# A change to a kernel

A Trainium2 kernel in Tile for eight cores. Each change is traced through the code before it is run; then its result is given, and at the end why.

## The inputs

From the reference program:

~~~python
D_MODEL = 1024
BATCH = 1
SEQ = 512
DEPTH = 1
DEC_BATCH = 1
DEC_SEQ = 512
PAST_LEN = 128
MIX_W = D_MODEL
POOL_W = MIX_W // 2
POOL_WINDOWS = (2, 4, 8, 16)
N_POOL_GROUPS = len(POOL_WINDOWS)
POOL_GC = POOL_W // N_POOL_GROUPS
N_HEADS = 8
QK_NOPE = 64
QK_ROPE = 32
QK_DIM = QK_NOPE + QK_ROPE
V_DIM = 64
ATT_W = N_HEADS * V_DIM
Q_LORA = 384
KV_LORA = 256
ROPE_BASE = 10000.0
Q_BLOCK = 128
ATTN_SCALE = 1.0 / math.sqrt(QK_DIM)
IN_W = POOL_W + Q_LORA + KV_LORA + QK_ROPE
D_FF = int(math.ceil(D_MODEL * 8 / 3 / 256) * 256)
PLE_DIM = 256
EPS = 1e-6
kernel_name = "hybrid_pool_mla_encoder"
_drawn_inputs = setup_float32
def setup_float32(seed: int = 0) -> dict:
    key = jax.random.key(0)
    ks = jax.random.split(key, 24)
    f = jnp.float32
    def nrm(k, shape, fan_in):
        return jax.random.normal(k, shape, f) * (fan_in ** -0.5)
    def gain(k, shape):
        return 1.0 + 0.1 * jax.random.normal(k, shape, f)
    L = DEPTH
    return {
        "x_prompt": jax.random.normal(ks[0], (BATCH, SEQ, D_MODEL), f),
        "x_sample": jax.random.normal(ks[1], (DEC_BATCH, DEC_SEQ, D_MODEL), f),
        "p_prompt": jax.random.normal(ks[2], (DEPTH, BATCH, SEQ, PLE_DIM), f),
        "p_sample": jax.random.normal(ks[3], (DEPTH, DEC_BATCH, DEC_SEQ, PLE_DIM), f),
        "ln1": gain(ks[4], (L, D_MODEL)),
        "w_in": nrm(ks[5], (L, D_MODEL, IN_W), D_MODEL),
        "w_pool": nrm(ks[6], (L, N_POOL_GROUPS, POOL_GC, POOL_GC), POOL_GC),
        "pool_scale": gain(ks[7], (L, POOL_W)),
        "q_a_norm": gain(ks[8], (L, Q_LORA)),
        "w_qb": nrm(ks[9], (L, Q_LORA, N_HEADS * QK_DIM), Q_LORA),
        "kv_a_norm": gain(ks[10], (L, KV_LORA)),
        "w_kvb": nrm(ks[11], (L, KV_LORA, N_HEADS * (QK_NOPE + V_DIM)), KV_LORA),
        "q_norm": gain(ks[12], (L, QK_DIM)),
        "k_norm": gain(ks[13], (L, QK_DIM)),
        "w_o": nrm(ks[14], (L, MIX_W, D_MODEL), MIX_W),
        "ln2": gain(ks[15], (L, D_MODEL)),
        "w_gate": nrm(ks[16], (L, D_MODEL, D_FF), D_MODEL),
        "w_up": nrm(ks[17], (L, D_MODEL, D_FF), D_MODEL),
        "w_down": nrm(ks[18], (L, D_FF, D_MODEL), D_FF),
        "ple_norm": gain(ks[19], (L, D_MODEL)),
        "w_ple_gate": nrm(ks[20], (L, D_MODEL, D_MODEL), D_MODEL),
        "w_ple_proj": nrm(ks[21], (L, PLE_DIM, D_MODEL), PLE_DIM),
    }
def setup_float32(seed=0):
    import zlib
    import numpy as np
    out = dict(_drawn_inputs(seed))
    spreads = {}
    factors = {'q_a_norm': 8.0,
     'kv_a_norm': 6.068,
     'q_norm': 8.0,
     'k_norm': 8.0,
     'ple_norm': 19.616,
     'pool_scale': 3.946,
     'ln2': 2.917}
    for name, (base, spread) in spreads.items():
        noise = np.random.default_rng([zlib.crc32(name.encode()), seed]).standard_normal(out[name].shape)
        drawn = base * np.exp(spread * noise) if base else spread * noise
        out[name] = __import__('jax').numpy.asarray(drawn.astype(out[name].dtype))
    for name, factor in factors.items():
        out[name] = (out[name] * factor).astype(out[name].dtype)
    return out
def setup_inputs():
    return {k: jnp.asarray(v).astype(jnp.bfloat16) for k, v in setup_float32(0).items()}
~~~

## The kernel

This version passes the check below. Parts that the changes do not touch are left out, as marked.

~~~python
import math
import numpy as np
import concourse.bass as bass
import concourse.tile as tile
from concourse import mybir
from concourse.libnrt import (
    PhysicalAddress,
    get_dma_mask_from_physical,
    logical_to_physical_core_id,
)
BF = mybir.dt.bfloat16
HF = mybir.dt.float16
F32 = mybir.dt.float32
AF = mybir.ActivationFunctionType
OP = mybir.AluOpType
AX = mybir.AxisListType
ET = mybir.EngineType
D = 1024
FH = 1408
NF = FH // 128
EPS = 1e-6
SCALE = 1.0 / math.sqrt(96.0)
SEQ = 512
WINDOWS = (2, 4, 8, 16)
# ... lines 25 to 59 left out
def _peer(arm, rank):
    lg = arm.logical - arm.logical % 8 + rank
    ph = logical_to_physical_core_id(lg, arm.node_id_4, trn_type="TRN2")
    pa = PhysicalAddress.from_phys(ph)
    return pa, get_dma_mask_from_physical(arm.pa.phys, ph)
def kernel(tc: tile.TileContext, ins: dict, outs: list) -> None:
# ... lines 66 to 73 left out
    with (
        tc.sbuf_pool(name="sb", bufs=1) as sb,
        tc.tile_pool(name="wk", bufs=2) as wk,
        tc.tile_pool(name="psa", bufs=1, space=bass.MemoryType.PSUM) as psa,
        tc.tile_pool(name="psb", bufs=7, space=bass.MemoryType.PSUM) as psb,
        tc.manual_schedule(),
    ):
        T = lambda shape, dt, name: sb.tile(shape, dt, name=name)
        def sm(name, shape=(128, 512), dt=F32):
            return psb.tile(list(shape), dt, name=name, tag="sm")
        ident = T([128, 128], BF, "ident")
# ... lines 85 to 91 left out
        w_in = sb.tile([128, 8, 1184], BF, name="w_in", tag="w_in")
# ... lines 93 to 95 left out
        w_o = sb.tile([128, 8, D], BF, name="w_o", tag="w_o")
        w_g = T([128, 8, FH], BF, "w_g")
        w_u = T([128, 8, FH], BF, "w_u")
        w_pp = T([128, 2, D], BF, "w_pp")
        gqr = T([128, 2, 32], BF, "gqr")
        kT = T([97, 8, 128], HF, "kT")
        kT_o = T([97, 3, 8, 128], HF, "kT_o")
        va = T([128, 8, 65], BF, "va")
        va_o = T([128, 3, 8, 65], BF, "va_o")
        u = T([128, 512], BF, "u")
        edge = T([128, 512], BF, "edge")
        u2T = T([128, 8, 128], BF, "u2T")
        u2T_o = T([128, 8, 128], BF, "u2T_o")
        R = T([128, 128], F32, "R")
        R_o = T([128, 128], F32, "R_o")
        part = T([128, D], BF, "part")
        part_o = T([128, D], BF, "part_o")
        res = T([128, D], BF, "res")
        g_all = T([128, 8, D], BF, "g_all")
# ... lines 115 to 123 left out
        G = T([96, 1], F32, "G")
        nc.vector.memset(G[:], 1.0)
        nc.vector.memset(kT_o[96:97], 1.0)
        scratch = psa.tile([128, 512], F32, name="scratch")
        def warm(n, cols=512):
            for _ in range(n):
                nc.tensor.matmul(scratch[:, :cols], lhsT=zero[:, 0:128], rhs=zero[:, :cols], start=True, stop=True)
        with tc.collective(
            replica_groups=[list(range(8))],
            shared_outs=[kT_o[0:96], va_o[:], edge[0:32], u2T_o[:], R_o[:], part_o[:], g_all[:]],
            sems=14,
        ) as cc:
            SYNC = mybir.DependencyInfo(mybir.DependencyClass.Sync, mybir.DependencyReason.DATA)
            stream = []
            def load(dst, src, depth=4):
                i = nc.sync.dma_start(out=dst, in_=src)
                if len(stream) >= depth:
                    tc.add_manual_dep(i.ins, stream[-depth].name, SYNC, reason="weight stream")
                stream.append(i.ins)
# ... lines 143 to 181 left out
            for i in range(2):
                load(w_pp[:, i : i + 1], w_pp_v[:, i : i + 1], 3)
            for i in range(8):
                load(w_o[:, i : i + 1], w_o_v[:, i : i + 1], 3)
            w_g_v = ins["w_gate"][0].rearrange("(c p) n -> p c n", p=128)
            w_u_v = ins["w_up"][0].rearrange("(c p) n -> p c n", p=128)
            for a in range(0, FH, 256):
                b = min(a + 256, FH)
                for wt, wv in ((w_g, w_g_v), (w_u, w_u_v)):
                    for h in range(0, 8, 4):
                        load(wt[:, h : h + 4, a:b], wv[:, h : h + 4, a:b], 3)
            w_d = sb.tile([128, NF, D], BF, name="w_d", tag="w_in")
            w_d_v = ins["w_down"][0].rearrange("(c p) n -> p c n", p=128)
            for f in range(NF):
                load(w_d[:, f : f + 1], w_d_v[:, f : f + 1])
            w_pg = sb.tile([128, 8, D], BF, name="w_pg", tag="w_o")
            w_pg_v = ins["w_ple_gate"][0].rearrange("(c p) n -> p c n", p=128)
            for i in range(8):
                load(w_pg[:, i : i + 1], w_pg_v[:, i : i + 1])
            nc.scalar.preload_act_table_set("natural_log_exp_and_others")
            ones = T([128, 128], F32, "ones")
            nc.gpsimd.memset(ones[:], 1.0)
# ... lines 204 to 208 left out
            nc.vector.tensor_copy(out=ident_h[:], in_=ident[:])
            ident_f = T([128, 128], F32, "ident_f")
            nc.gpsimd.tensor_copy(out=ident_f[:], in_=ident[:])
            def rstd(ss, n, name):
                l = T([128, 1], F32, name + "_l")
                o = T([128, 1], F32, name)
                m = T([128, 1], F32, name + "_m")
                nc.scalar.activation(out=l[:], in_=ss, func=AF.Ln, scale=1.0 / n, bias=eps[:])
                nc.scalar.activation(out=o[:], in_=l[:], func=AF.Exp, scale=-0.5)
                nc.gpsimd.tensor_scalar(out=m[:], in0=l[:], scalar1=-0.5, scalar2=None, op0=OP.mult)
                return o, m
            def sumsq(src, n, name, scale=1.0):
                junk = wk.tile([128, n], BF, name=name + "_j", tag="junk")
                ss = T([128, 1], F32, name + "_ss")
                nc.scalar.activation(out=junk[:], in_=src, func=AF.Square, scale=scale, accum_out=ss[:])
                return ss
# ... lines 225 to 229 left out
            def gains_a():
                nc.tensor.transpose(gps[:, :8], ga[:8, :], ident[:8, :8])
                nc.vector.tensor_copy(out=gT[0][:, :8], in_=gps[:, :8])
            xT = T([128, 8, 128], HF, "xT")
            def evac_gain(dst, ps, nm, a, b):
                g = gcols(nm, a, b).unsqueeze(2).broadcast_to([128, b - a, 128])
                nc.vector.tensor_tensor(out=dst[:, a:b, :], in0=ps, in1=g, op=OP.mult)
# ... lines 237 to 244 left out
            evac_gain(xT, xps[0][:], "ln1", 0, 4)
            evac_gain(xT, xps[1][:, 0:2], "ln1", 4, 6)
            ssx = sumsq(x[:], D, "x")
            r1, _ = rstd(ssx[:], D, "r1")
            for c in (6, 7):
                nc.scalar.activation(out=xT[:, c, :], in_=xps[2][:, c - 6, :], func=AF.Copy, scale=gcol("ln1", c))
            def win(ps, cols, cs):
                a, b = cols
                for c in cs:
                    nc.tensor.matmul(ps[:, : b - a], lhsT=xT[:, c, :], rhs=w_in[:, c, a:b], start=c == 0, stop=c == 7)
            def scaled(ps, n, name):
                cn = T([128, n], HF, name + "_n")
                nc.vector.tensor_scalar(out=cn[:], in0=ps[:, :n], scalar1=r1[:], scalar2=None, op0=OP.mult)
                return cn
            def latent_T(cn, n, name, gain):
                k = n // 128
                tp = sm(f"{name}_t", (128, 4, 128), HF)
                for c in range(k):
                    nc.tensor.transpose(tp[:, c, :], cn[:, c * 128 : (c + 1) * 128], ident_h[:])
                cT = T([128, k, 128], HF, name + "_T")
                evac_gain(cT, tp[:, :k], gain, 0, k)
                return cT
            warm(3, 256)
            KV, Q, PL = (896, 1184), (512, 896), (0, 512)
# ... lines 269 to 290 left out
                    )
            kvh = [kvp[j][:].rearrange("p (h d) -> p h d", d=128) for j in range(2)]
            win(zq, Q, (4, 5, 6, 7))
            tabs = []
            for i in range(2):
                tb = T([128, 2, 32], F32, f"tab{i}")
                nc.gpsimd.tensor_tensor(
                    out=tb[:], in0=rope_t[:], in1=gqr[:, i, :].unsqueeze(1).broadcast_to([128, 2, 32]), op=OP.mult
                )
                tabs.append(tb)
            tabq, tabk = tabs
            ktmp = T([128, 2, 32], F32, "ktmp")
            nc.gpsimd.tensor_tensor(out=ktmp[:], in0=kr[:].unsqueeze(1).broadcast_to([128, 2, 32]), in1=tabk[:], op=OP.mult)
            krope = T([128, 2, 16], F32, "krope")
            nc.gpsimd.tensor_tensor(out=krope[:], in0=ktmp[:, :, 0:16], in1=ktmp[:, :, 16:32], op=OP.add)
            kbias = T([128, 1], F32, "kbias")
            nc.gpsimd.tensor_scalar(out=kbias[:], in0=sskr[:], scalar1=EPS, scalar2=None, op0=OP.add)
            def headsq(srcs, d, name, scale):
                out = []
                sqs = []
                for j, src in enumerate(srcs):
                    sq = wk.tile([128, 4, 96], BF, name=f"{name}_sq{j}", tag="hsq")
# ... lines 313 to 335 left out
            def k_half(j):
                hs = slice(4 * j, 4 * j + 4)
                rks, rko = rk[j]
                nc.gpsimd.tensor_tensor(
                    out=k_sb[:, hs, 64:96], in0=krf, in1=rko[:].unsqueeze(2).broadcast_to([128, 4, 32]), op=OP.mult
                )
                nc.vector.tensor_tensor(
                    out=k_sb[:, hs, 0:64], in0=kvh[j][:, :, 0:64], in1=rks[:].unsqueeze(2).broadcast_to([128, 4, 64]), op=OP.mult
                )
            def heads_T(j, src, name):
                ps = sm(f"{name}{j}", (96, 4, 128), HF)
                for h in range(4):
                    nc.tensor.transpose(ps[:, h, :], src[:, 4 * j + h, :], ident_h[:])
                return ps
            k_half(0)
            cqT = latent_T(cqn, 384, "cq", "q_a_norm")
            k_half(1)
            ssq_ = sumsq(zq[:, :384], 384, "cq", scale=r1[:])
            rsq, mq = rstd(ssq_[:], 384, "rsq")
            for j in range(2):
                nc.scalar.activation(out=va[:, 4 * j : 4 * j + 4, 0:64], in_=kvh[j][:, :, 64:128], func=AF.Copy, scale=rskv[:])
            kt0 = heads_T(0, k_sb, "kTp")
            nc.vector.tensor_copy(out=kT[0:96, 0:4, :], in_=kt0[:])
            gps3 = sm("gpsc", (128, 32), BF)
            nc.tensor.transpose(gps3[:, :at], gb[:at, :], ident[:at, :at])
            qp = [sm(f"qp{j}") for j in range(2)]
            def queries(j):
                for c in range(3):
                    nc.tensor.matmul(
                        qp[j][:, 0:384], lhsT=cqT[:, c, :], rhs=w_qb[:, c, 384 * j : 384 * j + 384], start=c == 0, stop=c == 2
                    )
            queries(0)
            kt1 = heads_T(1, k_sb, "kTp")
            nc.vector.tensor_copy(out=kT[0:96, 4:8, :], in_=kt1[:])
            queries(1)
            zp = sm("zp")
            win(zp, PL, range(6))
            s_k, s_v, s_e, s_u, s_r, s_p, *s_out = cc.sems
            def send(arm, items, sem):
                tr = []
                for to, lim, pieces in items:
                    pa, mask = _peer(arm, to)
                    mask &= lim
                    for d, s in pieces:
                        tr.append(
                            bass.RemoteDMATransfer(
                                dma_engine_mask=mask,
                                srcs=[s],
                                dsts=[bass.Dst(d, rid=pa.rid, pnc=pa.pnc, write_sem=sem.sem)],
                            )
                        )
                cc.remote_dma_fused(tr)
            def share(arm, r, dst, src, sem):
                n = 96 if src is kT else 128
                send(arm, [(r ^ j, m, [(dst[0:n, j - 1], src[0:n])]) for j, m in ((2, 0x5555), (3, 0xAAAA))], sem)
                send(arm, [(r ^ 1, 0xFFFF, [(dst[0:n, 0], src[0:n])])], sem)
            for arm in tc.SwitchCoreId([ET.Pool]):
                r = arm.logical % 8
                share(arm, r, kT_o, kT, s_k)
                share(arm, r, va_o, va, s_v)
            cc.wait_inc(s_k, 32, acquire=[kT_o[0:96]])
            cc.wait_inc(s_v, 32, acquire=[va_o[:]])
            qh = [qp[j][:, 0:384].rearrange("p (h d) -> p h d", d=96) for j in range(2)]
            nq = rows["q_norm"][1]
# ... lines 400 to 407 left out
            for j in range(2):
                sq = wk.tile([128, 4, 96], BF, name=f"q_sq{j}", tag="hsq")
# ... lines 410 to 414 left out
            def rotate(j):
                qtmp = wk.tile([128, 4, 2, 32], F32, name=f"qtmp{j}", tag="qtmp")
# ... lines 417 to 453 left out
            for arm in tc.SwitchCoreId([ET.Pool]):
# ... lines 455 to 460 left out
                send(arm, items, s_e)
            cc.wait_inc(s_e, 16, acquire=[edge[0:32]])
            proj = T([128, 2, 512], HF, "proj")
            def ple_proj(j):
                for c in range(2):
                    nc.tensor.matmul(
                        scratch[:], lhsT=pT[:, c, :], rhs=w_pp[:, c, 512 * j : 512 * j + 512], start=c == 0, stop=c == 1
                    )
                nc.scalar.activation(out=proj[:, j, :], in_=scratch[:], func=AF.Copy, scale=0.5)
            yT = T([128, 8, 128], BF, "yT")
            ya = T([128, 8, 64], BF, "ya")
            yaf = ya[:].rearrange("p h d -> p (h d)")
            opt = {}
            pts = {}
            def scores(h):
                sp = sm(f"sp{h}")
                nc.tensor.matmul(sp[:, 0:128], lhsT=qT[0:96, h, :], rhs=kT[0:96, h, :], start=True, stop=True)
                nc.tensor.matmul(sp[:, 128:512], lhsT=qT[0:96, h, :], rhs=kT_o[0:96, :, h, :], start=True, stop=True)
                nc.vector.tensor_reduce(out=nmz[h % 3][:, 96:97], in_=sp[:], axis=AX.X, op=OP.max, negate=True)
            def negmax(h):
                rp = scratch[0:97, 128 * (h % 2) : 128 * (h % 2) + 128]
                nc.tensor.matmul(rp, lhsT=nmz[h % 3][:], rhs=ident[:], start=True, stop=True)
                nc.scalar.activation(out=qT[96:97, h, :], in_=scratch[96:97, 128 * (h % 2) : 128 * (h % 2) + 128], func=AF.Copy)
            def probs(h):
                st = sm(f"st{h}", (128, 4, 128))
                for s in range(4):
                    kk = kT[:, h, :] if s == 0 else kT_o[:, s - 1, h, :]
                    nc.tensor.matmul(st[:, s, :], lhsT=kk, rhs=qT[:, h, :], start=True, stop=True)
                pt = wk.tile([128, 4, 128], BF, name=f"pt{h}", tag="pt")
                nc.scalar.activation(out=pt[:], in_=st[:], func=AF.Exp, scale=SCALE)
                pts[h] = pt
            def values(h):
                hh, i = divmod(h, 4)
                if i == 0:
                    opt[hh] = sm(f"op{hh}", (128, 4, 65))
                for s in range(4):
                    vv = va[:, h, :] if s == 0 else va_o[:, s - 1, h, :]
                    nc.tensor.matmul(opt[hh][:, i, :], lhsT=pts[h][:, s, :], rhs=vv, start=s == 0, stop=s == 3)
            def normalise(hh):
                rc = wk.tile([128, 4, 1], F32, name=f"rc{hh}", tag="rc")
                nc.vector.reciprocal(out=rc[:], in_=opt[hh][:, :, 64:65])
                nc.vector.tensor_tensor(
                    out=ya[:, 4 * hh : 4 * hh + 4, :],
                    in0=opt[hh][:, :, 0:64],
                    in1=rc[:].broadcast_to([128, 4, 64]),
                    op=OP.mult,
                )
            def heads_out(hh):
                yap = sm(f"yap{hh}", (128, 2, 128), BF)
                for c in range(2):
                    cc_ = 2 * hh + c
                    nc.tensor.transpose(yap[:, c, :], yaf[:, 128 * cc_ : 128 * cc_ + 128], ident[:])
                nc.vector.tensor_copy(out=yT[:, 4 + 2 * hh : 6 + 2 * hh, :], in_=yap[:])
            def pool_mean():
                mp = sm("mp", (128, 4, 128))
                for g in range(4):
                    gs = slice(128 * g, 128 * g + 128)
                    nc.tensor.matmul(mp[:, g, :], lhsT=u[:, gs], rhs=band[:, g, :], start=True, stop=False)
                    nc.tensor.matmul(mp[:, g, :], lhsT=edge[:, gs], rhs=halo[:, g, :], start=False, stop=True)
                mT = T([128, 4, 128], BF, "mT")
                nc.vector.tensor_copy(out=mT[:], in_=mp[:])
                return mT
            def pool_out(mT):
                yp = sm("yp", (128, 4, 128))
                for g in range(4):
                    nc.tensor.matmul(yp[:, g, :], lhsT=w_pool[:, g, :], rhs=mT[:, g, :], start=True, stop=True)
                nc.vector.tensor_tensor(
                    out=yT[:, 0:4, :],
                    in0=yp[:],
                    in1=gcols("pool_scale", 0, 4).unsqueeze(2).broadcast_to([128, 4, 128]),
                    op=OP.mult,
                )
            def out_proj(cs, j):
                js_ = slice(512 * j, 512 * j + 512)
                for c in cs:
                    nc.tensor.matmul(hp1[j][:], lhsT=yT[:, c, :], rhs=w_o[:, c, js_], start=False, stop=c == 7)
            for h in range(10):
                if h < 8:
                    scores(h)
                if 2 <= h:
                    negmax(h - 2)
                if 3 <= h:
                    probs(h - 3)
                if 4 <= h:
                    values(h - 4)
                if h == 7:
                    mT = pool_mean()
                    normalise(0)
                if h == 9:
                    pool_out(mT)
            probs(7)
            values(6)
            heads_out(0)
            out_proj(range(4), 0)
            values(7)
            normalise(1)
            nc.scalar.preload_act_table_set("silu_and_others")
            hp1[1] = sm("hp11")
            nc.tensor.matmul(hp1[1][:], lhsT=ident[:], rhs=x[:, 512:1024], start=True, stop=False)
            out_proj(range(4), 1)
            pT = T([128, 2, 128], BF, "pT")
            ptp = sm("ptp", (128, 2, 128), BF)
            for c in range(2):
                nc.tensor.transpose(ptp[:, c, :], p[:, 128 * c : 128 * c + 128], ident[:])
            nc.scalar.activation(out=pT[:], in_=ptp[:], func=AF.Copy)
            heads_out(1)
            out_proj((4, 5), 0)
            out_proj((4, 5), 1)
            out_proj((6, 7), 0)
            out_proj((6, 7), 1)
            h1 = T([128, D], HF, "h1")
            ss2 = T([128, 2], F32, "ss2")
            def square(src, j, ss, scale):
                junk = wk.tile([128, 512], BF, name=f"{ss.name}_j{j}", tag="junk2")
                nc.scalar.activation(
                    out=junk[:], in_=src[:, 512 * j : 512 * j + 512], func=AF.Square, scale=scale, accum_out=ss[:, j : j + 1]
                )
            def rsqrt(ss, e, name):
                a = T([128, 1], F32, name + "_a")
                o = T([128, 1], F32, name)
                b = T([128, 1], F32, name + "_b")
                nc.gpsimd.tensor_scalar(out=a[:], in0=ss[:, 0:1], scalar1=e, scalar2=None, op0=OP.add)
                nc.gpsimd.tensor_tensor(out=b[:], in0=ss[:, 1:2], in1=a[:], op=OP.add)
                nc.gpsimd.tensor_tensor(out=o[:], in0=b[:], in1=mhalf[:], op=OP.pow)
                return o
            def transposed(src, dst, gain, a, name):
                ps = sm(f"{name}{a}", (128, 2, 128), HF)
                for c in range(2):
                    nc.tensor.transpose(ps[:, c, :], src[:, 128 * (a + c) : 128 * (a + c) + 128], ident_h[:])
                if a % 4:
                    for c in range(2):
                        nc.scalar.activation(out=dst[:, a + c, :], in_=ps[:, c, :], func=AF.Copy, scale=gcol(gain, a + c))
                else:
                    g = gcols(gain, a, a + 2).unsqueeze(2).broadcast_to([128, 2, 128])
                    nc.vector.tensor_tensor(out=dst[:, a : a + 2, :], in0=ps[:], in1=g, op=OP.mult)
            def h1_half(j):
                js = 512 * j
                nc.vector.tensor_copy(out=h1[:, js : js + 256], in_=hp1[j][:, 0:256])
                nc.scalar.activation(out=h1[:, js + 256 : js + 512], in_=hp1[j][:, 256:512], func=AF.Copy)
                transposed(h1, u2T, "ln2", 4 * j, "u2t")
                transposed(h1, u2T, "ln2", 4 * j + 2, "u2t")
            h1_half(0)
            ple_proj(0)
            hid = [T([128, NF, 128], BF, f"hid{s}") for s in range(2)]
            sides = ((u2T, R), (u2T_o, R_o))
            def ffn_matmuls(s, pst, w, f, i, cs, one):
                fs = slice(128 * f, 128 * f + 128)
                for c in cs:
                    nc.tensor.matmul(
                        pst[:, i, :],
                        lhsT=w[:, c, fs],
                        rhs=sides[s][0][:, c, :],
                        start=c == 0 and (i == 0 or one),
                        stop=c == 7 and (i == 3 or one),
                    )
            def ffn_act(s, a, b, gp, up):
                n = b - a
                gr = wk.tile([128, 4, 128], F32, name=f"gr{s}{a}", tag="gr")
# ... lines 619 to 621 left out
                sl = wk.tile([128, 4, 128], BF, name=f"sl{s}{a}", tag="sl")
# ... lines 623 to 631 left out
                ffn_act(s, a, b, gp, up)
            gp = sm("gp00", (128, 4, 128))
            up = sm("up00", (128, 4, 128))
            for f in range(4):
                ffn_matmuls(0, gp, w_g, f, f, range(4), False)
                ffn_matmuls(0, up, w_u, f, f, range(4), False)
                if f == 0:
                    h1_half(1)
                if f == 1:
                    ple_proj(1)
            for j in range(2):
                square(h1, j, ss2, D**-0.5)
            rr = rsqrt(ss2, EPS, "rr")
            diag = T([128, 128], F32, "diag")
            nc.vector.tensor_scalar(out=diag[:], in0=ident_f[:], scalar1=rr[:], scalar2=None, op0=OP.mult)
            for arm in tc.SwitchCoreId([ET.Pool]):
                send(arm, [(arm.logical % 8 ^ 1, 0xFFFF, [(u2T_o[:], u2T[:])])], s_u)
            for f in range(4):
                ffn_matmuls(0, gp, w_g, f, f, range(4, 8), False)
                ffn_matmuls(0, up, w_u, f, f, range(4, 8), False)
            nc.tensor.matmul(scratch[:, 0:128], lhsT=ones[:], rhs=diag[:], start=True, stop=True)
            nc.scalar.activation(out=R[:], in_=scratch[:, 0:128], func=AF.Copy)
            for arm in tc.SwitchCoreId([ET.Pool]):
                send(arm, [(arm.logical % 8 ^ 1, 0xFFFF, [(R_o[:], R[:])])], s_r)
            cc.wait_inc(s_u, 16, acquire=[u2T_o[:]])
            cc.wait_inc(s_r, 16, acquire=[R_o[:]])
            ffn_act(0, 0, 4, gp, up)
            ffn_group(1, 0)
# ... lines 660 to 663 left out
            def down(hd, dst, j, fs=range(NF)):
                for f in fs:
                    nc.tensor.matmul(
                        dst, lhsT=hd[:, f, :], rhs=w_d[:, f, 512 * j : 512 * j + 512], start=f == 0, stop=f == NF - 1
                    )
# ... lines 669 to 672 left out
            for arm in tc.SwitchCoreId([ET.Pool]):
                r = arm.logical % 8
                send(arm, [(r ^ 1, 0xFFFF, [(part_o[:], part[:])])], s_p)
            cc.wait_inc(s_p, 16, acquire=[part_o[:]])
            h2 = T([128, D], HF, "h2")
            hb = T([128, D], F32, "hb")
            base = T([128, D], HF, "base")
            ssp = T([128, 2], F32, "ssp")
            nT = T([128, 8, 128], BF, "nT")
            dp0 = [sm(f"dp0{j}") for j in range(2)]
            down(hid[0], dp0[0][:], 0)
            for j in range(2):
                js = slice(512 * j, 512 * j + 512)
                nc.vector.scalar_tensor_tensor(
                    out=hb[:, js], in0=part_o[:, js], scalar=rr[:], in1=h1[:, js], op0=OP.mult, op1=OP.add
                )
            def residual(j):
                js = slice(512 * j, 512 * j + 512)
                nc.vector.scalar_tensor_tensor(
                    out=h2[:, js], in0=dp0[j][:], scalar=rr[:], in1=hb[:, js], op0=OP.mult, op1=OP.add
                )
            residual(0)
            down(hid[0], dp0[1][:], 1, range(5))
            for a in (0, 2):
                transposed(h2, nT, "ple_norm", a, "plt")
            square(h2, 0, ssp, 2.0 * D**-0.5)
            down(hid[0], dp0[1][:], 1, range(5, NF))
            residual(1)
            nc.gpsimd.tensor_tensor(out=base[:, 0:512], in0=h2[:, 0:512], in1=proj[:, 0, :], op=OP.add)
            square(h2, 1, ssp, 2.0 * D**-0.5)
            pg = [sm(f"plg{q}", (128, 256)) for q in range(4)]
            def gate(q, cs):
                for c in cs:
                    nc.tensor.matmul(
                        pg[q][:], lhsT=nT[:, c, :], rhs=w_pg[:, c, 256 * q : 256 * q + 256], start=c == 0, stop=c == 7
                    )
            gate(0, range(2))
            for a in (4, 6):
                transposed(h2, nT, "ple_norm", a, "plt")
            rp_half = rsqrt(ssp, 4.0 * EPS, "rph")
            nc.gpsimd.tensor_tensor(out=base[:, 512:1024], in0=h2[:, 512:1024], in1=proj[:, 1, :], op=OP.add)
            gate(0, range(2, 4))
            gate(1, range(4))
            projf = proj[:].rearrange("p a b -> p (a b)")
            for q in range(4):
                gate(q, range(4, 8) if q < 2 else range(8))
                qs = slice(256 * q, 256 * q + 256)
                th = wk.tile([128, 256], HF, name=f"th{q}", tag="th")
                nc.scalar.activation(out=th[:], in_=pg[q][:], func=AF.Tanh, scale=rp_half[:])
                nc.vector.tensor_tensor(out=th[:], in0=th[:], in1=projf[:, qs], op=OP.mult)
                nc.vector.tensor_tensor(out=res[:, qs], in0=th[:], in1=base[:, qs], op=OP.add)
            for arm in tc.SwitchCoreId([ET.Pool, ET.SP]):
                r = arm.logical % 8
                for q in range(4):
# ... lines 727 to 731 left out
                        continue
                    o0, o1 = (outs[i][0].rearrange("(r p) d -> p r d", p=128) for i in range(2))
                    nc.sync.dma_start(out=o0[:, 0, qs], in_=res[:, qs])
                    cc.wait_inc(far, 4 * 8, acquire=[g_all[:, 4:8, qs]])
                    nc.sync.dma_start(out=o1[:, :, qs], in_=g_all[:, 4:8, qs])
                    cc.wait_inc(near, 3 * 16, acquire=[g_all[:, 1:4, qs]])
                    nc.sync.dma_start(out=o0[:, 1:4, qs], in_=g_all[:, 1:4, qs])
~~~

## The check

Each version is built for the chip and then run in the instruction-level simulator with its race detector on. The run must end, and the outputs must be finite and agree with the reference within bounds. A version can fail by a data race, a semaphore race, a deadlock, NaN or inf, wrong values, a read of memory that it has not written, or a refusal by the build. The simulator fills memory that was never written with NaN and refuses most reads of bytes that still belong to an earlier tile. Tile gives a tile its slot at its first write; tiles of one tag take their slots in the order in which the code first writes them, while other ready work may be reordered; a deadlock over slots is found when the kernel is built.

## Change 1, to the kernel above

~~~diff
--- before.py
+++ after.py
@@ -131,7 +131,7 @@
         with tc.collective(
             replica_groups=[list(range(8))],
             shared_outs=[kT_o[0:96], va_o[:], edge[0:32], u2T_o[:], R_o[:], part_o[:], g_all[:]],
-            sems=14,
+            sems=16,
         ) as cc:
             SYNC = mybir.DependencyInfo(mybir.DependencyClass.Sync, mybir.DependencyReason.DATA)
             stream = []
@@ -182,22 +182,16 @@
             for i in range(2):
                 load(w_pp[:, i : i + 1], w_pp_v[:, i : i + 1], 3)
             for i in range(8):
-                load(w_o[:, i : i + 1], w_o_v[:, i : i + 1], 3)
+                load(w_o[:, i : i + 1], w_o_v[:, i : i + 1], 3 if i < 4 else 4)
             w_g_v = ins["w_gate"][0].rearrange("(c p) n -> p c n", p=128)
             w_u_v = ins["w_up"][0].rearrange("(c p) n -> p c n", p=128)
-            for a in range(0, FH, 256):
+            def load_ffn(a):
                 b = min(a + 256, FH)
                 for wt, wv in ((w_g, w_g_v), (w_u, w_u_v)):
                     for h in range(0, 8, 4):
-                        load(wt[:, h : h + 4, a:b], wv[:, h : h + 4, a:b], 3)
-            w_d = sb.tile([128, NF, D], BF, name="w_d", tag="w_in")
-            w_d_v = ins["w_down"][0].rearrange("(c p) n -> p c n", p=128)
-            for f in range(NF):
-                load(w_d[:, f : f + 1], w_d_v[:, f : f + 1])
-            w_pg = sb.tile([128, 8, D], BF, name="w_pg", tag="w_o")
-            w_pg_v = ins["w_ple_gate"][0].rearrange("(c p) n -> p c n", p=128)
-            for i in range(8):
-                load(w_pg[:, i : i + 1], w_pg_v[:, i : i + 1])
+                        load(wt[:, h : h + 4, a:b], wv[:, h : h + 4, a:b])
+            load_ffn(0)
+            load_ffn(256)
             nc.scalar.preload_act_table_set("natural_log_exp_and_others")
             ones = T([128, 128], F32, "ones")
             nc.gpsimd.memset(ones[:], 1.0)
@@ -209,13 +203,14 @@
             nc.vector.tensor_copy(out=ident_h[:], in_=ident[:])
             ident_f = T([128, 128], F32, "ident_f")
             nc.gpsimd.tensor_copy(out=ident_f[:], in_=ident[:])
-            def rstd(ss, n, name):
+            def rstd(ss, n, name, scaled=True):
                 l = T([128, 1], F32, name + "_l")
                 o = T([128, 1], F32, name)
-                m = T([128, 1], F32, name + "_m")
+                m = T([128, 1], F32, name + "_m") if scaled else None
                 nc.scalar.activation(out=l[:], in_=ss, func=AF.Ln, scale=1.0 / n, bias=eps[:])
                 nc.scalar.activation(out=o[:], in_=l[:], func=AF.Exp, scale=-0.5)
-                nc.gpsimd.tensor_scalar(out=m[:], in0=l[:], scalar1=-0.5, scalar2=None, op0=OP.mult)
+                if scaled:
+                    nc.gpsimd.tensor_scalar(out=m[:], in0=l[:], scalar1=-0.5, scalar2=None, op0=OP.mult)
                 return o, m
             def sumsq(src, n, name, scale=1.0):
                 junk = wk.tile([128, n], BF, name=name + "_j", tag="junk")
@@ -245,7 +240,7 @@
             evac_gain(xT, xps[0][:], "ln1", 0, 4)
             evac_gain(xT, xps[1][:, 0:2], "ln1", 4, 6)
             ssx = sumsq(x[:], D, "x")
-            r1, _ = rstd(ssx[:], D, "r1")
+            r1 = rstd(ssx[:], D, "r1", False)[0]
             for c in (6, 7):
                 nc.scalar.activation(out=xT[:, c, :], in_=xps[2][:, c - 6, :], func=AF.Copy, scale=gcol("ln1", c))
             def win(ps, cols, cs):
@@ -291,20 +286,18 @@
                     )
             kvh = [kvp[j][:].rearrange("p (h d) -> p h d", d=128) for j in range(2)]
             win(zq, Q, (4, 5, 6, 7))
-            tabs = []
-            for i in range(2):
-                tb = T([128, 2, 32], F32, f"tab{i}")
+            kbias = T([128, 1], F32, "kbias")
+            nc.gpsimd.tensor_scalar(out=kbias[:], in0=sskr[:], scalar1=EPS, scalar2=None, op0=OP.add)
+            tabq, tabk = (T([128, 2, 32], F32, f"tab{i}") for i in range(2))
+            def table(tb, i):
                 nc.gpsimd.tensor_tensor(
                     out=tb[:], in0=rope_t[:], in1=gqr[:, i, :].unsqueeze(1).broadcast_to([128, 2, 32]), op=OP.mult
                 )
-                tabs.append(tb)
-            tabq, tabk = tabs
+            table(tabk, 1)
             ktmp = T([128, 2, 32], F32, "ktmp")
             nc.gpsimd.tensor_tensor(out=ktmp[:], in0=kr[:].unsqueeze(1).broadcast_to([128, 2, 32]), in1=tabk[:], op=OP.mult)
             krope = T([128, 2, 16], F32, "krope")
             nc.gpsimd.tensor_tensor(out=krope[:], in0=ktmp[:, :, 0:16], in1=ktmp[:, :, 16:32], op=OP.add)
-            kbias = T([128, 1], F32, "kbias")
-            nc.gpsimd.tensor_scalar(out=kbias[:], in0=sskr[:], scalar1=EPS, scalar2=None, op0=OP.add)
             def headsq(srcs, d, name, scale):
                 out = []
                 sqs = []
@@ -350,10 +343,12 @@
             k_half(0)
             cqT = latent_T(cqn, 384, "cq", "q_a_norm")
             k_half(1)
+            table(tabq, 0)
             ssq_ = sumsq(zq[:, :384], 384, "cq", scale=r1[:])
             rsq, mq = rstd(ssq_[:], 384, "rsq")
             for j in range(2):
                 nc.scalar.activation(out=va[:, 4 * j : 4 * j + 4, 0:64], in_=kvh[j][:, :, 64:128], func=AF.Copy, scale=rskv[:])
+            warm(1, 256)
             kt0 = heads_T(0, k_sb, "kTp")
             nc.vector.tensor_copy(out=kT[0:96, 0:4, :], in_=kt0[:])
             gps3 = sm("gpsc", (128, 32), BF)
@@ -364,14 +359,15 @@
                     nc.tensor.matmul(
                         qp[j][:, 0:384], lhsT=cqT[:, c, :], rhs=w_qb[:, c, 384 * j : 384 * j + 384], start=c == 0, stop=c == 2
                     )
+            warm(1, 384)
             queries(0)
             kt1 = heads_T(1, k_sb, "kTp")
             nc.vector.tensor_copy(out=kT[0:96, 4:8, :], in_=kt1[:])
             queries(1)
             zp = sm("zp")
             win(zp, PL, range(6))
-            s_k, s_v, s_e, s_u, s_r, s_p, *s_out = cc.sems
-            def send(arm, items, sem):
+            s_k, s_v, s_e, s_u, s_r, s_p, l_k, l_v, *s_out = cc.sems
+            def send(arm, items, sem, done=None):
                 tr = []
                 for to, lim, pieces in items:
                     pa, mask = _peer(arm, to)
@@ -384,15 +380,15 @@
                                 dsts=[bass.Dst(d, rid=pa.rid, pnc=pa.pnc, write_sem=sem.sem)],
                             )
                         )
-                cc.remote_dma_fused(tr)
-            def share(arm, r, dst, src, sem):
+                cc.remote_dma_fused(tr, local_sem=done)
+            def share(arm, r, dst, src, sem, done):
                 n = 96 if src is kT else 128
-                send(arm, [(r ^ j, m, [(dst[0:n, j - 1], src[0:n])]) for j, m in ((2, 0x5555), (3, 0xAAAA))], sem)
-                send(arm, [(r ^ 1, 0xFFFF, [(dst[0:n, 0], src[0:n])])], sem)
+                send(arm, [(r ^ j, m, [(dst[0:n, j - 1], src[0:n])]) for j, m in ((2, 0x5555), (3, 0xAAAA))], sem, done)
+                send(arm, [(r ^ 1, 0xFFFF, [(dst[0:n, 0], src[0:n])])], sem, done)
             for arm in tc.SwitchCoreId([ET.Pool]):
                 r = arm.logical % 8
-                share(arm, r, kT_o, kT, s_k)
-                share(arm, r, va_o, va, s_v)
+                share(arm, r, kT_o, kT, s_k, l_k)
+                share(arm, r, va_o, va, s_v, l_v)
             cc.wait_inc(s_k, 32, acquire=[kT_o[0:96]])
             cc.wait_inc(s_v, 32, acquire=[va_o[:]])
             qh = [qp[j][:, 0:384].rearrange("p (h d) -> p h d", d=96) for j in range(2)]
@@ -462,11 +458,12 @@
             cc.wait_inc(s_e, 16, acquire=[edge[0:32]])
             proj = T([128, 2, 512], HF, "proj")
             def ple_proj(j):
+                prp = sm(f"prp{j}")
                 for c in range(2):
                     nc.tensor.matmul(
-                        scratch[:], lhsT=pT[:, c, :], rhs=w_pp[:, c, 512 * j : 512 * j + 512], start=c == 0, stop=c == 1
+                        prp[:], lhsT=pT[:, c, :], rhs=w_pp[:, c, 512 * j : 512 * j + 512], start=c == 0, stop=c == 1
                     )
-                nc.scalar.activation(out=proj[:, j, :], in_=scratch[:], func=AF.Copy, scale=0.5)
+                nc.scalar.activation(out=proj[:, j, :], in_=prp[:], func=AF.Copy, scale=0.5)
             yT = T([128, 8, 128], BF, "yT")
             ya = T([128, 8, 64], BF, "ya")
             yaf = ya[:].rearrange("p h d -> p (h d)")
@@ -478,9 +475,9 @@
                 nc.tensor.matmul(sp[:, 128:512], lhsT=qT[0:96, h, :], rhs=kT_o[0:96, :, h, :], start=True, stop=True)
                 nc.vector.tensor_reduce(out=nmz[h % 3][:, 96:97], in_=sp[:], axis=AX.X, op=OP.max, negate=True)
             def negmax(h):
-                rp = scratch[0:97, 128 * (h % 2) : 128 * (h % 2) + 128]
+                rp = (scratch if h % 2 else sm(f"nr{h}"))[0:97, 0:128]
                 nc.tensor.matmul(rp, lhsT=nmz[h % 3][:], rhs=ident[:], start=True, stop=True)
-                nc.scalar.activation(out=qT[96:97, h, :], in_=scratch[96:97, 128 * (h % 2) : 128 * (h % 2) + 128], func=AF.Copy)
+                nc.scalar.activation(out=qT[96:97, h, :], in_=rp[96:97, :], func=AF.Copy)
             def probs(h):
                 st = sm(f"st{h}", (128, 4, 128))
                 for s in range(4):
@@ -518,12 +515,15 @@
                     nc.tensor.matmul(mp[:, g, :], lhsT=u[:, gs], rhs=band[:, g, :], start=True, stop=False)
                     nc.tensor.matmul(mp[:, g, :], lhsT=edge[:, gs], rhs=halo[:, g, :], start=False, stop=True)
                 mT = T([128, 4, 128], BF, "mT")
+                return mp, mT
+            def pool_proj(mean):
+                mp, mT = mean
                 nc.vector.tensor_copy(out=mT[:], in_=mp[:])
-                return mT
-            def pool_out(mT):
                 yp = sm("yp", (128, 4, 128))
                 for g in range(4):
                     nc.tensor.matmul(yp[:, g, :], lhsT=w_pool[:, g, :], rhs=mT[:, g, :], start=True, stop=True)
+                return yp
+            def pool_out(yp):
                 nc.vector.tensor_tensor(
                     out=yT[:, 0:4, :],
                     in0=yp[:],
@@ -534,37 +534,46 @@
                 js_ = slice(512 * j, 512 * j + 512)
                 for c in cs:
                     nc.tensor.matmul(hp1[j][:], lhsT=yT[:, c, :], rhs=w_o[:, c, js_], start=False, stop=c == 7)
-            for h in range(10):
-                if h < 8:
-                    scores(h)
+            pT = T([128, 2, 128], BF, "pT")
+            for h in range(8):
+                scores(h)
+                if h == 1:
+                    ptp = sm("ptp", (128, 2, 128), BF)
+                    for c in range(2):
+                        nc.tensor.transpose(ptp[:, c, :], p[:, 128 * c : 128 * c + 128], ident[:])
+                    nc.scalar.activation(out=pT[:], in_=ptp[:], func=AF.Copy)
+                    warm(2, 256)
                 if 2 <= h:
                     negmax(h - 2)
                 if 3 <= h:
                     probs(h - 3)
                 if 4 <= h:
                     values(h - 4)
-                if h == 7:
+                if h == 6:
                     mT = pool_mean()
-                    normalise(0)
-                if h == 9:
-                    pool_out(mT)
+            normalise(0)
+            negmax(6)
+            probs(5)
+            values(4)
+            negmax(7)
+            yp = pool_proj(mT)
+            probs(6)
+            values(5)
+            pool_out(yp)
             probs(7)
+            heads_out(0)
+            ple_proj(0)
             values(6)
-            heads_out(0)
+            hp1[1] = sm("hp11")
+            nc.tensor.matmul(hp1[1][:], lhsT=ident[:], rhs=x[:, 512:1024], start=True, stop=False)
             out_proj(range(4), 0)
             values(7)
             normalise(1)
             nc.scalar.preload_act_table_set("silu_and_others")
-            hp1[1] = sm("hp11")
-            nc.tensor.matmul(hp1[1][:], lhsT=ident[:], rhs=x[:, 512:1024], start=True, stop=False)
             out_proj(range(4), 1)
-            pT = T([128, 2, 128], BF, "pT")
-            ptp = sm("ptp", (128, 2, 128), BF)
-            for c in range(2):
-                nc.tensor.transpose(ptp[:, c, :], p[:, 128 * c : 128 * c + 128], ident[:])
-            nc.scalar.activation(out=pT[:], in_=ptp[:], func=AF.Copy)
+            out_proj((4, 5), 0)
             heads_out(1)
-            out_proj((4, 5), 0)
+            ple_proj(1)
             out_proj((4, 5), 1)
             out_proj((6, 7), 0)
             out_proj((6, 7), 1)
@@ -583,24 +592,36 @@
                 nc.gpsimd.tensor_tensor(out=b[:], in0=ss[:, 1:2], in1=a[:], op=OP.add)
                 nc.gpsimd.tensor_tensor(out=o[:], in0=b[:], in1=mhalf[:], op=OP.pow)
                 return o
-            def transposed(src, dst, gain, a, name):
+            def transposed(src, dst, gain, a, name, eng, n=2):
                 ps = sm(f"{name}{a}", (128, 2, 128), HF)
-                for c in range(2):
+                for c in range(n):
                     nc.tensor.transpose(ps[:, c, :], src[:, 128 * (a + c) : 128 * (a + c) + 128], ident_h[:])
-                if a % 4:
-                    for c in range(2):
+                if eng is nc.scalar:
+                    for c in range(n):
                         nc.scalar.activation(out=dst[:, a + c, :], in_=ps[:, c, :], func=AF.Copy, scale=gcol(gain, a + c))
                 else:
-                    g = gcols(gain, a, a + 2).unsqueeze(2).broadcast_to([128, 2, 128])
-                    nc.vector.tensor_tensor(out=dst[:, a : a + 2, :], in0=ps[:], in1=g, op=OP.mult)
-            def h1_half(j):
-                js = 512 * j
-                nc.vector.tensor_copy(out=h1[:, js : js + 256], in_=hp1[j][:, 0:256])
-                nc.scalar.activation(out=h1[:, js + 256 : js + 512], in_=hp1[j][:, 256:512], func=AF.Copy)
-                transposed(h1, u2T, "ln2", 4 * j, "u2t")
-                transposed(h1, u2T, "ln2", 4 * j + 2, "u2t")
-            h1_half(0)
-            ple_proj(0)
+                    g = gcols(gain, a, a + n).unsqueeze(2).broadcast_to([128, n, 128])
+                    nc.vector.tensor_tensor(out=dst[:, a : a + n, :], in0=ps[:, :n], in1=g, op=OP.mult)
+            for i in range(2):
+                nc.vector.tensor_copy(out=h1[:, 256 * i : 256 * i + 256], in_=hp1[0][:, 256 * i : 256 * i + 256])
+            for i in range(2):
+                nc.scalar.activation(
+                    out=h1[:, 512 + 256 * i : 768 + 256 * i], in_=hp1[1][:, 256 * i : 256 * i + 256], func=AF.Copy
+                )
+            for a, eng in ((0, nc.vector), (2, nc.vector), (4, nc.scalar), (6, nc.scalar)):
+                transposed(h1, u2T, "ln2", a, "u2t", eng)
+            for arm in tc.SwitchCoreId([ET.Pool]):
+                send(arm, [(arm.logical % 8 ^ 1, 0xFFFF, [(u2T_o[:], u2T[:])])], s_u)
+            for a in range(512, FH, 256):
+                load_ffn(a)
+            w_d = sb.tile([128, NF, D], BF, name="w_d", tag="w_in")
+            w_d_v = ins["w_down"][0].rearrange("(c p) n -> p c n", p=128)
+            for f in range(NF):
+                load(w_d[:, f : f + 1], w_d_v[:, f : f + 1])
+            w_pg = sb.tile([128, 8, D], BF, name="w_pg", tag="w_o")
+            w_pg_v = ins["w_ple_gate"][0].rearrange("(c p) n -> p c n", p=128)
+            for i in range(8):
+                load(w_pg[:, i : i + 1], w_pg_v[:, i : i + 1])
             hid = [T([128, NF, 128], BF, f"hid{s}") for s in range(2)]
             sides = ((u2T, R), (u2T_o, R_o))
             def ffn_matmuls(s, pst, w, f, i, cs, one):
@@ -632,23 +653,15 @@
                 ffn_act(s, a, b, gp, up)
             gp = sm("gp00", (128, 4, 128))
             up = sm("up00", (128, 4, 128))
-            for f in range(4):
-                ffn_matmuls(0, gp, w_g, f, f, range(4), False)
-                ffn_matmuls(0, up, w_u, f, f, range(4), False)
-                if f == 0:
-                    h1_half(1)
-                if f == 1:
-                    ple_proj(1)
+            for cs in ((0, 1), (2, 3), (4, 5), (6, 7)):
+                for f in range(4):
+                    ffn_matmuls(0, gp, w_g, f, f, cs, False)
+                    ffn_matmuls(0, up, w_u, f, f, cs, False)
             for j in range(2):
                 square(h1, j, ss2, D**-0.5)
             rr = rsqrt(ss2, EPS, "rr")
             diag = T([128, 128], F32, "diag")
             nc.vector.tensor_scalar(out=diag[:], in0=ident_f[:], scalar1=rr[:], scalar2=None, op0=OP.mult)
-            for arm in tc.SwitchCoreId([ET.Pool]):
-                send(arm, [(arm.logical % 8 ^ 1, 0xFFFF, [(u2T_o[:], u2T[:])])], s_u)
-            for f in range(4):
-                ffn_matmuls(0, gp, w_g, f, f, range(4, 8), False)
-                ffn_matmuls(0, up, w_u, f, f, range(4, 8), False)
             nc.tensor.matmul(scratch[:, 0:128], lhsT=ones[:], rhs=diag[:], start=True, stop=True)
             nc.scalar.activation(out=R[:], in_=scratch[:, 0:128], func=AF.Copy)
             for arm in tc.SwitchCoreId([ET.Pool]):
@@ -677,45 +690,68 @@
             h2 = T([128, D], HF, "h2")
             hb = T([128, D], F32, "hb")
             base = T([128, D], HF, "base")
-            ssp = T([128, 2], F32, "ssp")
+            ssp = T([128, 3], F32, "ssp")
             nT = T([128, 8, 128], BF, "nT")
-            dp0 = [sm(f"dp0{j}") for j in range(2)]
-            down(hid[0], dp0[0][:], 0)
-            for j in range(2):
-                js = slice(512 * j, 512 * j + 512)
+            dp0 = [sm(f"dp0{i}") for i in range(3)]
+            parts = ((0, 512), (512, 768), (768, 1024))
+            def down0(i, fs):
+                a, b = parts[i]
+                for f in fs:
+                    nc.tensor.matmul(
+                        dp0[i][:, : b - a], lhsT=hid[0][:, f, :], rhs=w_d[:, f, a:b], start=f == 0, stop=f == NF - 1
+                    )
+            def residual(i):
+                a, b = parts[i]
                 nc.vector.scalar_tensor_tensor(
-                    out=hb[:, js], in0=part_o[:, js], scalar=rr[:], in1=h1[:, js], op0=OP.mult, op1=OP.add
-                )
-            def residual(j):
-                js = slice(512 * j, 512 * j + 512)
+                    out=h2[:, a:b], in0=dp0[i][:, : b - a], scalar=rr[:], in1=hb[:, a:b], op0=OP.mult, op1=OP.add
+                )
+                junk = wk.tile([128, 512], BF, name=f"ssp_j{i}", tag="junk2")
+                nc.scalar.activation(
+                    out=junk[:, : b - a], in_=h2[:, a:b], func=AF.Square, scale=2.0 * D**-0.5, accum_out=ssp[:, i : i + 1]
+                )
+            def half(i):
+                a, b = parts[i]
+                nc.gpsimd.tensor_tensor(out=base[:, a:b], in0=h2[:, a:b], in1=projf[:, a:b], op=OP.add)
+            projf = proj[:].rearrange("p a b -> p (a b)")
+            down0(0, range(NF))
+            for a in (0, 512):
                 nc.vector.scalar_tensor_tensor(
-                    out=h2[:, js], in0=dp0[j][:], scalar=rr[:], in1=hb[:, js], op0=OP.mult, op1=OP.add
+                    out=hb[:, a : a + 512], in0=part_o[:, a : a + 512], scalar=rr[:], in1=h1[:, a : a + 512], op0=OP.mult, op1=OP.add
                 )
             residual(0)
-            down(hid[0], dp0[1][:], 1, range(5))
-            for a in (0, 2):
-                transposed(h2, nT, "ple_norm", a, "plt")
-            square(h2, 0, ssp, 2.0 * D**-0.5)
-            down(hid[0], dp0[1][:], 1, range(5, NF))
+            down0(1, range(NF))
+            transposed(h2, nT, "ple_norm", 0, "plt", nc.vector)
+            transposed(h2, nT, "ple_norm", 2, "plt", nc.scalar)
+            part_sum = [T([128, 1], F32, f"ssp_s{i}") for i in range(2)]
+            nc.gpsimd.tensor_scalar(out=part_sum[0][:], in0=ssp[:, 0:1], scalar1=4.0 * EPS, scalar2=None, op0=OP.add)
+            half(0)
             residual(1)
-            nc.gpsimd.tensor_tensor(out=base[:, 0:512], in0=h2[:, 0:512], in1=proj[:, 0, :], op=OP.add)
-            square(h2, 1, ssp, 2.0 * D**-0.5)
+            down0(2, range(8))
+            nc.gpsimd.tensor_tensor(out=part_sum[1][:], in0=ssp[:, 1:2], in1=part_sum[0][:], op=OP.add)
+            half(1)
+            transposed(h2, nT, "ple_norm", 4, "plt", nc.scalar)
+            down0(2, range(8, NF))
+            residual(2)
             pg = [sm(f"plg{q}", (128, 256)) for q in range(4)]
             def gate(q, cs):
                 for c in cs:
                     nc.tensor.matmul(
                         pg[q][:], lhsT=nT[:, c, :], rhs=w_pg[:, c, 256 * q : 256 * q + 256], start=c == 0, stop=c == 7
                     )
-            gate(0, range(2))
-            for a in (4, 6):
-                transposed(h2, nT, "ple_norm", a, "plt")
-            rp_half = rsqrt(ssp, 4.0 * EPS, "rph")
-            nc.gpsimd.tensor_tensor(out=base[:, 512:1024], in0=h2[:, 512:1024], in1=proj[:, 1, :], op=OP.add)
-            gate(0, range(2, 4))
-            gate(1, range(4))
-            projf = proj[:].rearrange("p a b -> p (a b)")
+            gate(0, range(4))
+            transposed(h2, nT, "ple_norm", 6, "plt", nc.vector, 1)
+            transposed(h2, nT, "ple_norm", 7, "plt", nc.scalar, 1)
+            rp_half = T([128, 1], F32, "rph")
+            part_sum.append(T([128, 1], F32, "ssp_s2"))
+            nc.gpsimd.tensor_tensor(out=part_sum[2][:], in0=ssp[:, 2:3], in1=part_sum[1][:], op=OP.add)
+            nc.gpsimd.tensor_tensor(out=rp_half[:], in0=part_sum[2][:], in1=mhalf[:], op=OP.pow)
+            half(2)
+            gate(0, (4, 5))
+            gate(1, range(2))
+            gate(0, (6, 7))
             for q in range(4):
-                gate(q, range(4, 8) if q < 2 else range(8))
+                if q:
+                    gate(q, range(2 if q == 1 else 0, 8))
                 qs = slice(256 * q, 256 * q + 256)
                 th = wk.tile([128, 256], HF, name=f"th{q}", tag="th")
                 nc.scalar.activation(out=th[:], in_=pg[q][:], func=AF.Tanh, scale=rp_half[:])
@@ -732,7 +768,7 @@
                         continue
                     o0, o1 = (outs[i][0].rearrange("(r p) d -> p r d", p=128) for i in range(2))
                     nc.sync.dma_start(out=o0[:, 0, qs], in_=res[:, qs])
+                    cc.wait_inc(near, 3 * 16, acquire=[g_all[:, 1:4, qs]])
+                    nc.sync.dma_start(out=o0[:, 1:4, qs], in_=g_all[:, 1:4, qs])
                     cc.wait_inc(far, 4 * 8, acquire=[g_all[:, 4:8, qs]])
                     nc.sync.dma_start(out=o1[:, :, qs], in_=g_all[:, 4:8, qs])
-                    cc.wait_inc(near, 3 * 16, acquire=[g_all[:, 1:4, qs]])
-                    nc.sync.dma_start(out=o0[:, 1:4, qs], in_=g_all[:, 1:4, qs])
~~~

### Trace

1. The hunks, in order.
- `sems=16`: two more collective semaphores.
- Weight stream: `w_o` depths change; `load_ffn(a)` replaces the loop, only 0 and 256 run here; the `w_d` (tag `w_in`) and `w_pg` (tag `w_o`) loads leave this place.
- `rstd(..., scaled)`: the `_m` tile is skipped for `r1`.
- Rope tables: `kbias` first, then `tabk`; `tabq` follows `k_half(1)`.
- Two `warm` calls on `scratch`.
- `l_k`, `l_v` taken from `cc.sems`; `send` and `share` pass `local_sem=done`.
- `ple_proj` writes a new `sm` tile `prp{j}`.
- `negmax` uses `scratch` for odd h and `sm("nr{h}")` for even h.
- Pool functions are split in two; the attention loop is cut to 8 trips with a written-out tail; `ptp` and `hp11` move.
- `transposed` gains `eng` and `n`; `h1` copies are regrouped; the `u2T` send moves up; the remaining loads follow it.
- First FFN group runs in chunk pairs.
- Tail: `dp0` in three parts, `ssp` three columns, `part_sum`, and a regrouped `gate`.
- Output: near wait before far wait.

2. Semaphore counts. Before: 14 less six named leaves 8 in `s_out`. Now: 16 less eight leaves 8. The hidden output lines get the same number. `s_k` still gets two sends per core and is waited once at 32; its routes and masks are unchanged.

3. Does the local semaphore open a hazard? Each `share` calls `send` twice with `l_k`, or twice with `l_v`, and no printed line waits on either. If an explicit local semaphore means that the source read is no longer tracked, the exposed bytes are `kT[0:96]` and `va`. After the sends, `scores` and `probs` read `kT` and `values` reads `va`; no printed line writes them, and both have tiles of their own with no reuse of the slot. A late local completion therefore harms no data. How the collective retires an unwaited local semaphore at its exit is not printed, and the Trainium skill does not say. This remains an open risk with no printed failure.

4. Weight stream. FFN columns: `load_ffn(0)` and `load_ffn(256)` cover 0 to 512, which is what `f` 0..3 of `gp`/`up` reads. The later loop gives 512, 768, 1024, 1280, with the last b = 1408. All are issued in code before `ffn_group(1, 0)`. `w_d` needs the slot of `w_in`; its readers, the `win` calls, come before attention. `w_pg` needs the slot of `w_o`, last read by `out_proj((6, 7), 1)`, which now precedes the load in code. Each dependency points backward, so the SP queue cannot wait on something after it.

5. Names and first reads. `sskr` is not defined between the old and new place of `kbias` in printed lines, so it existed before both. `tabk` is written before `ktmp` reads it. `tabq` is written after `k_half(1)`; its consumer belongs to the query rotation, which comes after the sends. `headsq` and the lines after it are partly left out, but the visible names there serve the key side. `r1 = rstd(...)[0]` drops only the discarded `_`. `rsq, mq` keeps `scaled=True`.

6. `negmax`. For h=0 the tile is `nr0`, rows 0:97, columns 0:128; the matmul writes those 97 rows and ACT reads row 96. For h=1 it is `scratch`. `warm(2, 256)` at trip 1 writes `scratch` before any odd `negmax`; tile tracking orders later reuse. `nmz[h % 3]`: trip 6 writes nmz[0] and reads nmz[1] for h=4; trip 7 writes nmz[1] and reads nmz[2] for h=5; the tail reads nmz[0] and nmz[1] for 6 and 7. All still hold the right head.

7. Attention tail, tag `pt` with 2 slots. In trip 7 `probs(4)` reuses pt2's slot, freed by `values(2)` in trip 6. Tail: `probs(5)` needs pt3, read by `values(3)` in trip 7; `probs(6)` needs pt4, read by `values(4)` just before; `probs(7)` needs pt5, read by `values(5)` before. `values(6)` and `values(7)` follow. Every `probs(h)` follows `negmax(h)`: 5 in trip 7, 6 and 7 in the tail. No slot wait points forward.

8. PSUM, 7 `sm` slots plus `scratch`. Does a new tile wait on one whose last reader is later? `hp1[0]` is allocated in left-out lines and lives long. Trip 6: `hp10`, `op0`, `sp6`, `nr4`, `st3`, `mp`: six at most, even ignoring early ends. Trip 7: `hp10`, `op0`, `mp`, `sp7`, `st4`, where `nr4` and `st3` are already consumed in code. Then `normalise(0)` ends `op0`; `nr6`, `st5`, `op1`; `mp` ends at the `mT` copy, before `yp`'s first write. With `st6`, `st7`, `yap0`, `prp0`, `hp11`, the ones that must outlive their neighbour are `hp10`, `op1`, and for a time `yp`. The limit is not approached.

9. Pool and projection order. `mT` is now a pair, and `pool_proj(mT)` unpacks it. The `edge` wait stands before the loop, so `pool_mean` at trip 6 has its data. `pool_out(yp)` writes `yT[:, 0:4]` before `out_proj(range(4), 0)`. `heads_out(0)` follows `normalise(0)` and writes chunks 4 and 5, read by `out_proj((4, 5), 0)`. `heads_out(1)` follows `normalise(1)` and precedes the (6, 7) calls. `hp1[1]` is seeded by its identity matmul with `start=True` before any accumulation. `pT` is written in trip 1, before `ple_proj(0)`.

10. `h1` and `u2T`. Vector copies columns 0:256 and 256:512 from `hp1[0]`; ACT copies 512:768 and 768:1024 from `hp1[1]`. The four `transposed` calls at a = 0, 2, 4, 6 fill all eight chunks before the send. `eng is nc.scalar` picks between two paths that compute the same values, so even a failed identity test gives right results. `u2T_o` has only the remote writer, and its readers stay after `cc.wait_inc(s_u, 16, ...)`.

11. FFN accumulation. In pair (0, 1), f=0, c=0 is the only `start`; it clears the `has_written` bits of the whole bank, and f=1..3 overwrite on clear bits, then accumulate. Pairs (2, 3) through (6, 7) add. The Trainium skill states this idiom, with disjoint columns, as working. `gp` and `up` are different banks. The stop lands on f=3, c=7, the last matmul in each.

12. Tail slots and indices. `dp0` parts are 512, 256 and 256 columns. `residual(0)` needs `hb`, written just before it, over both halves. `plt0`, `plt2` read `h2` 0:512; `plt4` reads 512:768 after `residual(1)`; `plt6` and `plt7` with n=1 read 768:896 and 896:1024 after `residual(2)`. With n=1 only `ps[:, 0]` is written and read. First-write order is dp00, dp01, plt0, plt2, dp02, plt4, pg0, plt6, plt7, pg1, pg2, pg3: at most four of these live past their neighbours.

13. Gate chunks. pg0: 0..3, then 4, 5, then 6, 7. pg1: 0, 1, then 2..7. pg2 and pg3: 0..7. Each c occurs once, start at 0 and stop at 7. `nT` chunks 6 and 7 are written before `gate(0, (6, 7))`.

14. Norm. `ssp` columns 0, 1, 2 are each written by a Square before their Pool read; s0 adds `4.0 * EPS`, s1 and s2 add the rest, and the power gives the same half rstd. Pool reads only SBUF here: `ssp`, `part_sum`, `mhalf`, `h2`, `proj`. `projf` is assigned before the first `half` call.

15. Output. Only the order of two waits and two stores on SP changes. The sends are left out; they sit in the Pool and SP arm before the `continue`, and near and far use separate semaphores. Does waiting near first block far? Arrival of far data depends on other cores' sends, not on this wait. Closed.

16. Weighing. The riskiest new access is the unwaited local completion of the `kT` and `va` sends; the absence of any later write to these tiles closes the data side, and its retirement by the collective is unseen. The next is slot order in the attention tail, closed by step 8. The forecast is a pass.

Verdict before the run: it passes the check (chance of passing: 82 in 100).

### Result

The version failed with a semaphore race.

~~~text
concourse.bass_interp.WorkerRaceCondition: Worker process crashed during simulation: 3 (exit code 1), 4 (exit code 1), 5 (exit code 1), 6 (exit code 1), 7 (exit code 1), 8 (exit code 1)
Worker 3 raised bass_rust.SemaphoreRace: Pool (I-25514) clears semaphore 107:collective_6_88 from 32 to 0 but is not ordered after these increments of it, which may then land after it:
Pool (I-2971) (incremented it to 16)
Pool (I-2972) (incremented it to 32)
(The other workers' errors are in this exception's `raised`, and on stderr.)
~~~

## Trying a fix

In worker 3, Pool clears semaphore 107, `collective_6_88`, from 32 to 0, unordered after increments by I-2971 (to 16) and I-2972 (to 32). Counting from 0 in `cc.sems`, slot 6 is most likely `l_k`: `share` for `kT` calls `send` twice, and each fused send adds 16. The change's `local_sem=done` brought this in. Step 3 saw that nothing waits, but left the retirement open. No `cc.wait_inc` announces 32, so neither a later access nor the wait at the kernel's end covers it. `l_v` has the same gap for `va`. The repair can announce both counts. Placed after the join and limited to later writes of the sources, the announcements keep the local semaphores and leave attention's reads free.

~~~diff
--- before.py
+++ after.py
@@ -392,4 +392,6 @@
             cc.wait_inc(s_k, 32, acquire=[kT_o[0:96]])
             cc.wait_inc(s_v, 32, acquire=[va_o[:]])
+            cc.wait_inc(l_k, 32, acquire_for_writing=[kT[0:96]])
+            cc.wait_inc(l_v, 32, acquire_for_writing=[va[:]])
             qh = [qp[j][:, 0:384].rearrange("p (h d) -> p h d", d=96) for j in range(2)]
             nq = rows["q_norm"][1]
~~~

Each local semaphore gets two sends of 16, so 32 is reachable on every core, and the kernel's end must wait for it before the clear. No printed later line writes `kT` or `va`, so no engine should be held in between. The risks are that the build may refuse a source buffer in `acquire_for_writing=`, and that the first race may hide another fault. Neither has a sign in the printed lines, so a pass is likely. Chance of passing: 86 in 100.

The patched version passed the check.

The pass bears out that both counts of 32 are reached. The patch cures the missing order, gives up no part of the change, and was not run on a chip. "No `cc.wait_inc` announces 32" is too wide: `s_k` and `s_v` are announced at 32, `l_k` and `l_v` were not. The `l_v` line was not tested alone. No other printed `send` passes `done`, so none needs the same mend.

## Why change 1 failed

The rule, from the message and from how Tile ends a kernel: the clear of a collective semaphore must be ordered after every increment of it, and on such a semaphore the end waits only for announced counts. Before the change `send` passed no `local_sem`, so no explicit local semaphore had to be announced.

On a chip the missing order would most likely not show: the sends come before attention, the clear is far later in the code, and no printed line rewrites `kT` or `va` after the sends. That is not run.

The trace in hindsight. Step 3 asked whether source bytes could be overwritten and left the semaphore itself as "an open risk with no printed failure"; step 16 repeated that and forecast a pass. The printed code gave a warning: `s_k`, `s_v`, `s_e`, `s_u`, `s_r` and `s_p` each have a `cc.wait_inc`, while `l_k` and `l_v` appeared only in the unpacking and as `done`. Step 2 counted slots and did not pair each local semaphore with an announced total; the patched version does.

Step 8's "The limit is not approached" is false by its own count, six of seven slots. Its list of tiles that outlive their neighbours also leaves out `hp11`, which the `h1` copies read after `yap1` and `prp1` are done. Step 15 closed the output order rightly, but it treated `cc.wait_inc` as an executed wait. By default it executes nothing and only declares the count; the store that reads the acquired part of `g_all` is what waits.

To carry over. When a change hands a send an explicit `local_sem`, pair every such semaphore with a `cc.wait_inc` announcing its full count. Sources that are never rewritten remove the data hazard but not the race with the semaphore's clear.
